# A change to a kernel

A Trainium2 kernel in raw Bass. Each change is traced through the code before it is run; then its result is given, and at the end why.

## The inputs

From the reference program:

~~~python
D_MODEL = 1024
BATCH = 1
SEQ = 1024
DEPTH = 1
DEC_BATCH = 8
DEC_SEQ = 4
PAST_LEN = 4096
PAGE_SIZE = 128
N_MIXERS = 2
N_HEADS = 16
Q_LORA = 384
KV_LORA = 256
QK_NOPE = 64
QK_ROPE = 32
V_HEAD = 64
QK_HEAD = QK_NOPE + QK_ROPE
ROPE_THETA = 10000.0
ATTN_SCALE = QK_HEAD ** -0.5
Q_BLOCK = 128
CONV_W = 3
D_FF = 2816
RMS_EPS = 1e-6
LN_EPS = 1e-5
DEEPNORM_ALPHA = (2 * DEPTH) ** 0.25
DEEPNORM_BETA = (8 * DEPTH) ** -0.25
kernel_name = "mla_shortconv_convffn_deepnorm_step"
_drawn_inputs = setup_inputs
def setup_inputs(seed: int = 0) -> dict:
    key = jax.random.key(seed)
    ks = jax.random.split(key, 24)
    n_pages = PAST_LEN // PAGE_SIZE
    n_used = DEC_BATCH * n_pages
    n_pool = (n_used * 5) // 4
    nrm = jax.random.normal
    f32 = jnp.float32
    page_table = jax.random.permutation(ks[6], n_pool)[:n_used].reshape(DEC_BATCH, n_pages).astype(jnp.int32)
    return {
        'x_prompt': nrm(ks[0], (BATCH, SEQ, D_MODEL), f32),
        'x_sample': nrm(ks[1], (DEC_BATCH, DEC_SEQ, D_MODEL), f32),
        'cache_kv_latent': nrm(ks[2], (n_pool, PAGE_SIZE, KV_LORA), f32),
        'cache_k_rope': nrm(ks[3], (n_pool, PAGE_SIZE, QK_ROPE), f32),
        'state_conv_b': nrm(ks[4], (DEC_BATCH, CONV_W - 1, D_MODEL), f32),
        'state_ffn_conv': nrm(ks[5], (DEPTH, DEC_BATCH, CONV_W - 1, 2 * D_FF), f32),
        'page_table': page_table,
        'w_a_down': nrm(ks[7], (D_MODEL, Q_LORA + KV_LORA + QK_ROPE), f32) * D_MODEL ** -0.5,
        'g_q_norm': 1.0 + 0.01 * nrm(ks[8], (Q_LORA,), f32),
        'g_kv_norm': 1.0 + 0.01 * nrm(ks[9], (KV_LORA,), f32),
        'w_a_uq': nrm(ks[10], (Q_LORA, N_HEADS * QK_HEAD), f32) * Q_LORA ** -0.5,
        'w_a_uk': nrm(ks[11], (KV_LORA, N_HEADS, QK_NOPE), f32) * KV_LORA ** -0.5,
        'w_a_uv': nrm(ks[12], (KV_LORA, N_HEADS, V_HEAD), f32) * (KV_LORA ** -0.5 * DEEPNORM_BETA),
        'w_a_out': nrm(ks[13], (N_HEADS * V_HEAD, D_MODEL), f32) * ((N_HEADS * V_HEAD) ** -0.5 * DEEPNORM_BETA),
        'w_b_in': nrm(ks[14], (D_MODEL, 3 * D_MODEL), f32) * D_MODEL ** -0.5,
        'w_b_conv': nrm(ks[15], (CONV_W, D_MODEL), f32) * CONV_W ** -0.5,
        'w_b_out': nrm(ks[16], (D_MODEL, D_MODEL), f32) * (D_MODEL ** -0.5 * DEEPNORM_BETA),
        'w_f_up': nrm(ks[17], (DEPTH, D_MODEL, 2 * D_FF), f32) * D_MODEL ** -0.5,
        'w_f_conv': nrm(ks[18], (DEPTH, CONV_W, 2 * D_FF), f32) * CONV_W ** -0.5,
        'b_f_conv': 0.01 * nrm(ks[19], (DEPTH, 2 * D_FF), f32),
        'w_f_down': nrm(ks[20], (DEPTH, D_FF, D_MODEL), f32) * (D_FF ** -0.5 * DEEPNORM_BETA),
        'ln_g': 1.0 + 0.01 * nrm(ks[21], (DEPTH, 2, D_MODEL), f32),
        'ln_b': 0.01 * nrm(ks[22], (DEPTH, 2, D_MODEL), f32),
    }
def setup_inputs(seed=0):
    import zlib
    import numpy as np
    out = dict(_drawn_inputs(seed))
    spreads = {}
    factors = {'cache_kv_latent': 7.324,
     'cache_k_rope': 8.0,
     'g_q_norm': 8.0,
     'g_kv_norm': 5.411,
     'b_f_conv': 8.0,
     'ln_g': 3.815,
     'ln_b': 3.844}
    for name, (base, spread) in spreads.items():
        noise = np.random.default_rng([zlib.crc32(name.encode()), seed]).standard_normal(out[name].shape)
        drawn = base * np.exp(spread * noise) if base else spread * noise
        out[name] = __import__('jax').numpy.asarray(drawn.astype(out[name].dtype))
    for name, factor in factors.items():
        out[name] = (out[name] * factor).astype(out[name].dtype)
    return out
~~~

## The kernel

This version passes the check below. Parts that the changes do not touch are left out, as marked.

~~~python
from contextlib import ExitStack
import numpy as np
import concourse.bass as bass
from concourse import mybir
F32 = mybir.dt.float32
F32R = mybir.dt.float32r
I32 = mybir.dt.int32
ALU = mybir.AluOpType
ACT = mybir.ActivationFunctionType
AXX = mybir.AxisListType.X
P = 128
D_MODEL = 1024
# ... lines 13 to 37 left out
TT = SEQ // P + 1
CH = TOK // 3
DOWN = Q_LORA + KV_LORA + ROPE
# ... lines 41 to 50 left out
def refined_rsqrt(nc, out, root, v, tmp, chain, settle):
    chain(nc.vector.reciprocal(out, root))
    settle()
    chain(nc.vector.tensor_tensor(tmp, out, out, ALU.mult))
    settle()
    chain(nc.vector.tensor_tensor(tmp, tmp, v, ALU.mult))
    settle()
    chain(nc.vector.tensor_scalar(tmp, tmp, -0.5, 1.5, ALU.mult, ALU.add))
    settle()
    chain(nc.vector.tensor_tensor(out, out, tmp, ALU.mult))
    settle()
# ... lines 62 to 84 left out
def project(nc, io, m, sem):
    ps = m.ps
    with ExitStack() as ctx:
        def sb(name, shape, dt=F32):
            return ctx.enter_context(nc.sbuf_tensor(name, shape, dt))
# ... lines 90 to 116 left out
        c_in, out_l = s("p_consts"), [s("lat_out0"), s("lat_out1")]
# ... lines 118 to 154 left out
        def _(pool):
# ... lines 156 to 159 left out
            pool.dma_start(gq[:, :], io["g_q_norm"].rearrange("(o n) -> o n", o=1).to_broadcast([P, Q_LORA])).then_inc(c_in, 16)
            pool.dma_start(gkv[:, :], io["g_kv_norm"].rearrange("(o n) -> o n", o=1).to_broadcast([P, KV_LORA])).then_inc(c_in, 16)
            pool.dma_start(key[:, :, :], io["rope_key"]).then_inc(c_in, 16)
            pool.dma_start(maskf[:, :], io["mask_diag"]).then_inc(c_in, 16)
            conv = io["w_f_conv"].rearrange("o j (c p) -> (o j c) p", p=P)
            pool.dma_start(cst[:, 0, :], conv[0:88, :]).then_inc(c_in, 16)
            pool.dma_start(cst[0:44, 1, :], conv[88:132, :]).then_inc(c_in, 16)
            pool.dma_start(cst[44:88, 1, :], io["b_f_conv"].rearrange("o (c p) -> (o c) p", p=P)).then_inc(c_in, 16)
            pool.dma_start(cst[:, 2:10, :], io["state_ffn_conv"].rearrange("o b r (c p) -> (o b r c) p", p=P)
                           .rearrange("(k r) p -> r k p", r=88)).then_inc(c_in, 16)
            m.w.split_hi(nc, pool, 0)
        @block.tensor
        def _(pe):
# ... lines 173 to 225 left out
            pe.wait_ge(c_in, 128)
# ... lines 227 to 277 left out
        def _(dve):
            n_chain = [0]
            def chain(ins):
                n_chain[0] += 1
                ins.then_inc(vch, 1)
            def settle():
                dve.wait_ge(vch, n_chain[0])
# ... lines 285 to 310 left out
            dve.wait_ge(c_in, 128)
            for t in range(TT):
# ... lines 313 to 316 left out
                nc.vector.tensor_scalar(mean[0:r, b, 0:1], ssq[0:r, b, 0:1], 1.0 / Q_LORA, RMS_EPS, ALU.mult, ALU.add)
                nc.vector.tensor_scalar(mean[0:r, b, 1:2], ssq[0:r, b, 1:2], 1.0 / KV_LORA, RMS_EPS, ALU.mult, ALU.add).then_inc(ms_ok, 1)
                x1, x2 = d[0:r, b, DOWN - 32:DOWN - 16], d[0:r, b, DOWN - 16:DOWN]
# ... lines 320 to 323 left out
                nc.vector.tensor_tensor(rt[0:r, 0, :], x1, cos, ALU.mult)
                nc.vector.tensor_tensor(rt[0:r, 1, :], x2, sin, ALU.mult)
                nc.vector.tensor_tensor(rt[0:r, 2, :], x1, sin, ALU.mult)
                chain(nc.vector.tensor_tensor(rt[0:r, 3, :], x2, cos, ALU.mult))
                settle()
                for at in (DOWN - ROPE, DOWN):
                    nc.vector.tensor_tensor(nrm[0:r, b, at:at + 16], rt[0:r, 0, :], rt[0:r, 1, :], ALU.subtract)
                    last = nc.vector.tensor_tensor(nrm[0:r, b, at + 16:at + 32], rt[0:r, 2, :], rt[0:r, 3, :], ALU.add)
                chain(last)
                dve.wait_ge(d_sd, t + 1)
                refined_rsqrt(nc, rstd[0:r, b, :], std[0:r, b, :], mean[0:r, b, :], corr[0:r, b, :], chain, settle)
                nc.vector.scalar_tensor_tensor(out=nrm[0:r, b, 0:Q_LORA], in0=d[0:r, b, 0:Q_LORA], scalar=rstd[0:r, b, 0:1],
                                               in1=gq[0:r, :], op0=ALU.mult, op1=ALU.mult)
                nc.vector.scalar_tensor_tensor(out=nrm[0:r, b, Q_LORA:Q_LORA + KV_LORA], in0=d[0:r, b, Q_LORA:Q_LORA + KV_LORA],
                                               scalar=rstd[0:r, b, 1:2], in1=gkv[0:r, :], op0=ALU.mult, op1=ALU.mult).then_inc(n_ok, 1)
# ... lines 339 to 345 left out
            chain(nc.vector.tensor_copy(m.cnew[:, 0:KV_LORA], lat))
            settle()
# ... lines 348 to 355 left out
class HeadWeights:
# ... lines 357 to 365 left out
    def load(self, sp, io, p):
        wq = io["w_a_uq"].rearrange("(k p) n -> p k n", p=P)
        for hh, to, n, at in ((0, 0, QK_HEAD, 0), (1, 0, ROPE, QK_HEAD + NOPE), (1, NOPE, NOPE, QK_HEAD)):
            sp.dma_start(self.q_staged[:, :, hh, to:to + n], wq[:, :, bass.ds(p * 2 * QK_HEAD + at, n)]).then_inc(self.staged, 16)
# ... lines 370 to 372 left out
    def split_hi(self, nc, pool, p):
# ... lines 374 to 376 left out
        for hh, rope in ((0, NOPE), (1, 0)):
            for at, to in ((rope + half, rope + ROPE), (rope, rope + ROPE + half)):
                last = nc.gpsimd.tensor_copy(q[:, :, hh, to:to + half], q[:, :, hh, at:at + half])
# ... lines 380 to 408 left out
def attend(nc, io, m, sem):
    ps = m.ps
    with ExitStack() as ctx:
        def sb(name, shape, dt=F32):
            return ctx.enter_context(nc.sbuf_tensor(name, shape, dt))
# ... lines 414 to 460 left out
        def _(pool):
            def pair(p, more):
                for kk in range(8):
# ... lines 464 to 470 left out
                    if kk == 1 and more:
# ... lines 472 to 478 left out
        def _(pe):
# ... lines 480 to 546 left out
            def values(p, kk, part):
                g, hh = kk // 2, kk % 2
                t = tp_before(2 * kk + 2)
                pe.wait_ge(th, p * TPU + t)
                pe.wait_ge(tl, p * TPU + t)
                pe.wait_ge(zero_ok, p * 8 + kk + 1)
                if hh == 0:
                    pe.wait_ge(os_ok, p * 4 + g)
                o = ps[:, 6, 0:2 * P]
                for j in range(part * (g + 1), (part + 1) * (g + 1)):
                    v = [a[:, j, hh * V_HEAD:hh * V_HEAD + P] for a in (v_hi, v_lo)]
                    last = mm3(o, v, [pt[:, hh, 0, j, :], pt[:, hh, 1, j, :]], hh == 0 and j == 0, hh == 1 and j == 2 * g + 1)
                if part == 0:
                    return
                last.then_inc(pv, 1)
                if hh == 1:
                    pe.wait_ge(rb_ok, p * NU + 4 * g + 4)
                    pe.wait_ge(of_ok, p * 4 + g)
                    for r in range(2):
                        last = nc.tensor.transpose(ps[:, 7, r * P:(r + 1) * P], rb[:, g % 2, r, :], m.ident[:, :])
                    last.then_inc(fin, 1)
            def pair(p):
                project_pair(p)
                pe.wait_ge(pj_dve, (p + 1) * len(PROJ_DVE))
                for n in range(NU + 1):
# ... lines 572 to 577 left out
                    if 3 <= n < NU - 1:
                        values(p, (n - 3) // 2, (n - 3) % 2)
                for kk in (NU // 2 - 2, NU // 2 - 1):
                    for part in range(2):
                        values(p, kk, part)
# ... lines 583 to 668 left out
        def _(dve):
# ... lines 670 to 676 left out
            def project_pair(p):
                for u, name in enumerate(PROJ):
# ... lines 679 to 682 left out
                    if name in Q_UNITS:
# ... lines 684 to 687 left out
                        nc.vector.tensor_tensor(qf[:, i % 2, :], src[:, 0:CH], tab[:, n, int(name[2]) * CH:int(name[2]) * CH + CH],
                                                ALU.mult).then_inc(qs_ok, 1)
# ... lines 690 to 721 left out
            def pt_lo(p, n):
                g, hh, r = UNITS[n]
                for j, (c, w) in enumerate(spans(2 * g + r)):
                    t = tp_before(n) + j
                    dve.wait_ge(th, p * TPU + t + 1)
                    dst = slice(c // P, (c + w) // P), slice(r * P, (r + 1) * P)
                    lo(pt[:, hh, 1, dst[0], dst[1]], ps[:, 4 + t % 2, 0:w].rearrange("p (k c) -> p k c", c=P),
                       pt[:, hh, 0, dst[0], dst[1]]).then_inc(tl, 1)
            def o_done(p, g):
                dve.wait_ge(os_ok, p * 4 + g + 1)
                dve.wait_ge(fin, p * 4 + g + 1)
                nc.vector.tensor_tensor(m.ot[:, bass.ds(p, 1), g * 2 * P:(g + 1) * 2 * P].rearrange("p o c -> p (o c)"),
                                        os_[:, :], ps[:, 7, 0:2 * P], ALU.mult).then_inc(of_ok, 1)
            def pair(p, more):
                project_pair(p)
                row_max(p, 0)
                for n in range(NU + 1):
                    if n + 1 < NU:
                        row_max(p, n + 1)
                    if n >= 1:
                        inverse(p, n - 1)
                        pt_lo(p, n - 1)
                    if n >= 7 and n % 4 == 3:
                        o_done(p, n // 4 - 1)
                    if n == 7 and more:
# ... lines 747 to 755 left out
            pair(pairs - 1, False)
NG = N_PAGES // 4
STEPS = NG + 1
SLOTS = 4
TILES = [(0, 0), (0, 1), (1, 0), (1, 1), (0, None), (1, None)]
def decode(nc, io, m, sem):
    ps = m.ps
    with ExitStack() as ctx:
        def sb(name, shape, dt=F32):
            return ctx.enter_context(nc.sbuf_tensor(name, shape, dt))
        c_st = sb("c_stage", [P, SLOTS, 2, 4, KV_LORA])
        r_st = sb("r_stage", [P, SLOTS, 2, 4, ROPE])
        ch = sb("c_halves", [P, 2, 2, 4, 2 * KV_LORA], F32R)
        rh = sb("r_halves", [P, 2, 2, 4, 4 * ROPE], F32R)
        ct = [[sb(f"ct_{n}{i}", [P, 2, KC, 4 * P], F32R) for n in ("hi", "lo")] for i in range(2)]
        rt = sb("rt", [4 * ROPE, 2, 2, 4 * P], F32R)
        sq_hi, sq_lo = sb("sq_hi", [P, 2, KC, 192], F32R), sb("sq_lo", [P, 2, KC, 192], F32R)
        sr = sb("sq_rope", [4 * ROPE, 2, 192], F32R)
        sq_f, sr_f = sb("sq_now", [P, KC, 2, 64]), sb("sq_rope_now", [ROPE, 2, 64])
        qrs = sb("q_rope_rotated", [ROPE, DEC_BATCH, H * DEC_SEQ])
        s_new = sb("scores_new", [P, N_SAMPLE])
        prob = sb("d_probs", [P, 2, 4 * P])
        pt = sb("d_probs_t", [P, 2, 4, 2, P], F32R)
        o = sb("o_quads", [P, 2, 2 * KV_LORA])
        on = sb("o_normed", [P, 2, KV_LORA])
        tmp = sb("o_tmp", [P, 2, KV_LORA])
# ... lines 782 to 788 stand in the diff
        s = sem
        c_in = [s(f"c_in{i}") for i in range(SLOTS)]
        zr = s("d_zeros")
        hi_ok, lo_ok, rh_ok, ro_ok = s("c_hi_ok"), s("c_lo_ok"), s("r_hi_ok"), s("r_ok")
        sq_a, sq_ok = s("sq_hi_ok"), s("sq_ok")
        tr, tr_a, tr_d = s("ct_psum"), s("ct_act"), s("ct_dve")
        sc, sm, fr, nm, ex = s("d_scores"), s("d_masked"), s("d_fresh"), s("d_max"), s("d_exp")
        pt_ps, pt_a, pt_d = s("d_pt_psum"), s("d_pt_hi"), s("d_pt_lo")
        pv, al_ok, o_ok = s("d_pv"), s("alpha_ok"), s("o_ok")
        ld_ok, li_ok, lb_ok, tm_ok, on_ok = s("ld_ok"), s("li_ok"), s("lb_ok"), s("tm_ok"), s("on_ok")
        fo_ps, fo_a, fo_d = s("fo_psum"), s("fo_act"), s("fo_done")
        wv_in, uv, sf_ok = s("wv_in"), s("uv_psum"), s("sq_now_ok")
        LOADS = 16 * (2 * 4 + 1)
        pairs = DEC_BATCH // 2
        block = ctx.enter_context(nc.Block())
        @block.sync
        def _(sp):
            def load(n, slot):
                sp.dma_start(r_st[:, slot, :, :, :], m.rope_rows[bass.ds(n * SLOTS + slot, 1)]
                             .rearrange("o p b j c -> p (o b) j c")).then_inc(c_in[slot], 16)
                for b in range(2):
                    for j in range(4):
                        page = sp.value_load(m.pages[0:1, bass.ds(n * SLOTS * 8 + (slot * 8 + b * 4 + j), 1)])
                        sp.dma_start(c_st[:, slot, b, j, :], io["cache_kv_latent"][bass.ds(page, 1)]
                                     .rearrange("o p c -> p (o c)")).then_inc(c_in[slot], 16)
            for slot in range(SLOTS):
# ... lines 815 to 822 left out
            sp.wait_ge(tr, before * len(TILES))
            sp.wait_ge(lo_ok, before)
            sp.dma_start(wuv, io["w_a_uv"].rearrange("(k p) h d -> p k (h d)", p=P)).then_inc(wv_in, 16)
        @block.gpsimd
        def _(pool):
            def rope_lo(q, x):
                slot, i = x % SLOTS, x % 2
                pool.wait_ge(rh_ok, q * NG + x + 1)
                for k in (1, 3):
                    last = nc.gpsimd.tensor_tensor(rh[:, i, :, :, k * ROPE:(k + 1) * ROPE], r_st[:, slot, :, :, :],
                                                   f32(rh[:, i, :, :, 0:ROPE]), ALU.subtract)
                last.then_inc(ro_ok, 1)
            def latent_lo(q, x):
                slot, i = x % SLOTS, x % 2
                pool.wait_ge(hi_ok, q * NG + x + 1)
                for b in range(2):
                    last = nc.gpsimd.tensor_tensor(ch[:, i, b, :, KV_LORA:2 * KV_LORA], c_st[:, slot, b, :, :],
                                                   f32(ch[:, i, b, :, 0:KV_LORA]), ALU.subtract)
                last.then_inc(lo_ok, 1)
            with pool.Fori(0, pairs) as q:
                rope_lo(q, 0)
                for x in range(NG):
                    if x + 1 < NG:
                        rope_lo(q, x + 1)
                    latent_lo(q, x)
# ... lines 848 to 857 stand in the diff
                    for j in range(4):
                        src = c_st[:, slot, b, j, k * P:(k + 1) * P] if k is not None else f32(rh[:, i, b, j, :])
                        last = nc.tensor.transpose(ps[:, u % 3, j * P:(j + 1) * P], src, m.ident[:, :])
                    last.then_inc(tr, 1)
            def read(q, x, u):
                if u < 0:
                    x, u = x - 1, u + len(TILES)
                if x >= 0:
                    pe.wait_ge(tr_a, (q * NG + x) * len(TILES) + u + 1)
                    pe.wait_ge(tr_d, (q * NG + x) * 4 + min(u + 1, 4))
                else:
                    pe.wait_ge(tr_a, q * NG * len(TILES))
                    pe.wait_ge(tr_d, q * NG * 4)
            def mm(o, ws, xs, first, last):
                nc.tensor.matmul(o, ws[0], xs[0], start=first, stop=False)
                nc.tensor.matmul(o, ws[0], xs[1], start=False, stop=False)
                return nc.tensor.matmul(o, ws[1], xs[0], start=False, stop=last)
            def scores(q, step):
                if step >= 2:
                    pe.wait_ge(ex, q * STEPS + step - 1)
                else:
                    pe.wait_ge(ex, q * STEPS)
                if step == 0:
                    pe.wait_ge(sf_ok, q + 1)
                    pe.wait_ge(sm, q)
# ... lines 883 to 897 left out
            def transposes(q, step):
                pe.wait_ge(ex, q * STEPS + step + 1)
                pe.wait_ge(pt_a, q * STEPS + step)
                pe.wait_ge(pt_d, q * STEPS + step)
                if step == 0:
                    pe.wait_ge(fo_d, 2 * q)
                    last = nc.tensor.transpose(ps[0:N_SAMPLE, 5, 0:P], prob[:, 0, 0:N_SAMPLE], m.ident[:, :])
                else:
                    for j in range(4):
                        last = nc.tensor.transpose(ps[:, 5, j * P:(j + 1) * P], prob[:, step % 2, j * P:(j + 1) * P], m.ident[:, :])
                last.then_inc(pt_ps, 1)
            def values(q, step):
                i, x = step % 2, step - 1
                pe.wait_ge(pt_a, q * STEPS + step + 1)
                pe.wait_ge(pt_d, q * STEPS + step + 1)
                if step:
                    pe.wait_ge(lo_ok, q * NG + x + 1)
                pe.wait_ge(o_ok, 2 * (q * STEPS + step))
                for b in range(2):
                    if step == 0:
                        last = nc.tensor.matmul(ps[:, 6 + b, :], pt[0:N_SAMPLE, i, 0, b, :], m.cnew[:, :], start=True, stop=True)
                    else:
                        for j in range(4):
                            last = nc.tensor.matmul(ps[:, 6 + b, :], pt[:, i, j, b, :], ch[:, x % 2, b, j, :], start=j == 0, stop=j == 3)
                    last.then_inc(pv, 1)
# ... lines 923 to 932 stand in the diff
                values(q, STEPS - 1)
                if more:
                    tiles(q + 1, 0)
                pe.wait_ge(on_ok, q + 1)
                pe.wait_ge(pt_a, (q + 1) * STEPS)
                pe.wait_ge(pt_d, (q + 1) * STEPS)
                for b in range(2):
                    for k in range(KC):
                        c = (2 * b + k) * P
                        last = nc.tensor.transpose(ps[:, 5, c:c + P], on[:, b, k * P:(k + 1) * P], m.ident[:, :])
                last.then_inc(fo_ps, 1)
            scores(0, 0)
            tiles(0, 0)
            with pe.Fori(0, pairs - 1) as q:
                pair(q, True)
            pair(pairs - 1, False)
            pe.wait_ge(wv_in, 16)
            pe.wait_ge(fo_d, 2 * pairs)
            pe.wait_ge(tr_a, pairs * NG * len(TILES))
            for p in range(PAIRS):
                for k in range(KC):
                    last = nc.tensor.matmul(ps[:, 0, p * 64:(p + 1) * 64], wuv[:, k, p * P:(p + 1) * P],
                                            olt[:, k, 2 * p:2 * p + 2, :].rearrange("p h t -> p (h t)"), start=k == 0, stop=k == KC - 1)
            last.then_inc(uv, 1)
        @block.scalar
        def _(act):
            def copy(out, in_):
                return nc.scalar.activation(out, in_, ACT.Copy)
            def queries(q):
                act.wait_ge(sc, q * STEPS)
# ... lines 963 to 969 left out
            def exp(q, step):
                i = step % 2
                act.wait_ge(nm, q * STEPS + step + 1)
                if step >= 2:
                    act.wait_ge(pt_ps, q * STEPS + step - 1)
                    act.wait_ge(ld_ok, q * STEPS + step - 1)
                else:
                    act.wait_ge(pt_ps, q * STEPS)
                    act.wait_ge(ld_ok, q * STEPS)
                src, w = (s_new[:, :], N_SAMPLE) if step == 0 else (ps[:, 3 + i, :], 4 * P)
                if step:
                    nc.scalar.activation(al[:, i:i + 1], neg[:, 1 - i:2 - i], ACT.Exp, bias=neg[:, i:i + 1], scale=-1.0)
                nc.scalar.activation(prob[:, i, 0:w], src, ACT.Exp, bias=neg[:, i:i + 1],
                                     accum_out=rs[:, i:i + 1]).then_inc(ex, 1)
            def tiles(q, x):
                i = x % 2
                for u, (b, k) in enumerate(TILES):
                    act.wait_ge(tr, (q * NG + x) * len(TILES) + u + 1)
                    dst = ct[i][0][:, b, k, :] if k is not None else rt[:, i, b, :]
                    copy(dst, ps[0:dst.shape[0], u % 3, :]).then_inc(tr_a, 1)
            def pt_hi(q, step):
                act.wait_ge(pt_ps, q * STEPS + step + 1)
                act.wait_ge(pv, 2 * (q * STEPS + (step - 1 if step >= 2 else 0)))
# ... lines 993 to 997 left out
            def rope_hi(q, x):
                slot, i = x % SLOTS, x % 2
                act.wait_ge(c_in[slot], (q * 2 + x // SLOTS + 1) * LOADS)
# ... lines 1001 to 1006 left out
            def latent_hi(q, x):
                slot, i = x % SLOTS, x % 2
                act.wait_ge(c_in[slot], (q * 2 + x // SLOTS + 1) * LOADS)
                act.wait_ge(lo_ok, q * NG + (x - 1 if x >= 2 else 0))
                act.wait_ge(pv, 2 * (q * STEPS + (x if x >= 2 else 0)))
# ... lines 1012 to 1014 left out
            def pair(q, more):
                for step in range(1, STEPS):
                    if step > 1:
                        tiles(q, step - 1)
# ... lines 1019 to 1022 left out
                    if more and step == NG:
                        rope_hi(q + 1, 0)
                    exp(q, step)
                if more:
                    queries(q + 1)
                pt_hi(q, STEPS - 1)
                if more:
                    exp(q + 1, 0)
                    tiles(q + 1, 0)
# ... lines 1032 to 1039 left out
            tiles(0, 0)
# ... lines 1041 to 1047 left out
        def _(dve):
# ... lines 1049 to 1052 left out
                lo(sq_lo[:, :, :, 64:128], sq_f[:, :, :, :].rearrange("p k b c -> p b k c"), sq_hi[:, :, :, 64:128])
                for k in (2, 3):
                    last = lo(sr[k * ROPE:(k + 1) * ROPE, :, 64:128], sr_f[:, :, :], sr[0:ROPE, :, 64:128])
                last.then_inc(sq_ok, 1)
            def spread(dst, src):
                for b in range(2):
                    for half in range(2):
                        last = nc.vector.tensor_copy(dst[half * 64:(half + 1) * 64, b:b + 1], src[b * 64:(b + 1) * 64, :])
                return last
            def row_max(q, step):
                i, at = step % 2, q * STEPS + step
                dve.wait_ge(sc, at + 1)
                dve.wait_ge(ex, q * STEPS + max(step - 1, 0))
                if step == 0:
                    nc.vector.tensor_tensor(s_new[:, :], ps[:, 3, 0:N_SAMPLE],
                                            m.mask_new[:, bass.ds(q, 1), :].rearrange("p o c -> p (o c)"), ALU.add).then_inc(sm, 1)
                    dve.wait_ge(sm, q + 1)
                    nc.vector.tensor_reduce(neg[:, 0:1], s_new[:, :], axis=AXX, op=ALU.max, negate=True).then_inc(nm, 1)
                else:
                    nc.vector.tensor_reduce(fresh[:, :], ps[:, 3 + i, :], axis=AXX, op=ALU.max, negate=True).then_inc(fr, 1)
                    dve.wait_ge(fr, q * NG + step)
                    nc.vector.tensor_tensor(neg[:, i:i + 1], neg[:, 1 - i:2 - i], fresh[:, :], ALU.min).then_inc(nm, 1)
            def denominators(q, step):
                i, at = step % 2, q * STEPS + step
                dve.wait_ge(ex, at + 1)
# ... lines 1078 to 1091 stand in the diff
            def pt_lo(q, step):
                dve.wait_ge(pt_a, q * STEPS + step + 1)
                i = step % 2
                if step == 0:
                    lo(pt[0:N_SAMPLE, i, 0, :, 64:P], ps[0:N_SAMPLE, 5, 0:P].rearrange("p (b c) -> p b c", b=2),
                       pt[0:N_SAMPLE, i, 0, :, 0:64]).then_inc(pt_d, 1)
                else:
                    lo(pt[:, i, :, :, 64:P], ps[:, 5, :].rearrange("p (j b c) -> p j b c", j=4, b=2),
                       pt[:, i, :, :, 0:64]).then_inc(pt_d, 1)
            def update(q, step):
                if step:
                    dve.wait_ge(al_ok, q * NG + step)
                else:
                    dve.wait_ge(on_ok, q)
                for b in range(2):
                    dve.wait_ge(pv, 2 * (q * STEPS + step) + b + 1)
                    if step == 0:
# ... lines 1109 to 1115 stand in the diff
                    nc.vector.memset(f32(a[:, b, :, 0:64]), 0.0)
                    nc.vector.memset(f32(a[:, b, :, 128:192]), 0.0)
            nc.vector.memset(f32(sr[:, :, 0:64]), 0.0)
            nc.vector.tensor_tensor(qrs[:, :, :], m.qr[:, 0, :, :], m.qr[:, 1, :, :], ALU.add)
            nc.vector.memset(f32(sr[:, :, 128:192]), 0.0).then_inc(zr, 1)
# ... lines 1121 to 1135 stand in the diff
                dve.wait_ge(ld_ok, (q + 1) * STEPS)
                nc.vector.reciprocal(linv[:, :], ld[:, i:i + 1]).then_inc(li_ok, 1)
                dve.wait_ge(li_ok, q + 1)
                spread(li_b, linv[:, :]).then_inc(lb_ok, 1)
                dve.wait_ge(lb_ok, q + 1)
                dve.wait_ge(o_ok, 2 * (q + 1) * STEPS)
                dve.wait_ge(fo_ps, q)
                for b in range(2):
                    last = nc.vector.tensor_scalar(on[:, b, :], o[:, b, 0:KV_LORA], li_b[:, b:b + 1], None, ALU.mult)
                last.then_inc(tm_ok, 1)
                dve.wait_ge(tm_ok, q + 1)
                for b in range(2):
                    last = nc.vector.scalar_tensor_tensor(out=on[:, b, :], in0=o[:, b, KV_LORA:2 * KV_LORA], scalar=li_b[:, b:b + 1],
                                                          in1=on[:, b, :], op0=ALU.mult, op1=ALU.add)
                last.then_inc(on_ok, 1)
                if more:
                    denominators(q + 1, 0)
                    tiles(q + 1, 0)
                dve.wait_ge(fo_a, q + 1)
                for b in range(2):
                    nc.vector.tensor_tensor(olt[:, :, :, bass.ds((2 * q + b) * DEC_SEQ, DEC_SEQ)],
                                            ps[:, 5, b * 2 * P:(b + 1) * 2 * P].rearrange("p (k c) -> p k c", k=KC)[:, :, 0:64]
                                            .rearrange("p k (h t) -> p k h t", t=DEC_SEQ),
                                            tmp[:, b, :].rearrange("p (k c) -> p k c", k=KC)[:, :, 0:64]
                                            .rearrange("p k (h t) -> p k h t", t=DEC_SEQ), ALU.add).then_inc(fo_d, 1)
# ... lines 1161 to 1163 left out
            tiles(0, 0)
# ... lines 1165 to 1167 left out
def layer_norm_rows(nc, dve, z, r, n, stats, mv, var, std, rstd, tmp, chain, settle, std_wait, var_ok):
    for h in range(2):
        chain(nc.vector.bn_stats(stats[0:r, h * 6:(h + 1) * 6], z[h]))
    settle()
    chain(nc.vector.bn_aggr(mv[0:r, :], stats[0:r, :]))
    settle()
    nc.vector.tensor_scalar(var[0:r, :], mv[0:r, 1:2], LN_EPS, None, ALU.add).then_inc(var_ok, 1)
    dve.wait_ge(var_ok, n + 1)
    dve.wait_ge(std_wait, n + 1)
    refined_rsqrt(nc, rstd[0:r, :], std[0:r, :], var[0:r, :], tmp[0:r, :], chain, settle)
def mix(nc, io, m, sem):
    ps = m.ps
    with ExitStack() as ctx:
        def sb(name, shape, dt=F32):
            return ctx.enter_context(nc.sbuf_tensor(name, shape, dt))
# ... lines 1183 to 1186 left out
        gb = sb("ln1_gb", [P, 2, D_MODEL])
# ... lines 1188 to 1192 left out
        c_in = s("m_consts")
        w_hi, w_lo = s("wo_hi_ok"), s("wo_lo_ok")
        o_hi, o_lo = s("o_hi_ok"), s("o_lo_ok")
        mm_ps, z_ok, var_ok, std_ok, n_ok, g_ok, x1 = s("mix_psum"), s("z_ok"), s("var_ok"), s("std_ok"), s("z_normed"), s("z_scaled"), s("x1_ok")
        tr, t_hi, t_lo = s("x1t_psum"), s("x1t_hi"), s("x1t_lo")
        vch = s("m_chain")
        block = ctx.enter_context(nc.Block())
        def cols(t):
            return slice(t * P, t * P + rows(t))
        @block.sync
        def _(sp):
            def load_x(t):
                src = io["x_prompt"][0, t * P:(t + 1) * P, :] if t < TT - 1 else io["x_sample"].rearrange("b t d -> (b t) d")
                sp.dma_start(x[0:rows(t), t % 2, :], src).then_inc(x_in[t % 2], 16)
            for k in range(KD):
                if k >= 2:
                    sp.wait_ge(w_lo, k - 1)
                sp.dma_start(wst[:, k % 2, :], io["w_a_out"][k * P:(k + 1) * P, :]).then_inc(w_in[k % 2], 16)
            load_x(0)
            load_x(1)
            for k, name in enumerate(("ln_g", "ln_b")):
                sp.dma_start(gb[:, k, :], io[name][0, 0:1, :].to_broadcast([P, D_MODEL])).then_inc(c_in, 16)
            for t in range(2, TT):
                sp.wait_ge(z_ok, t - 1)
                load_x(t)
# ... lines 1218 to 1224 stand in the diff
                pool.wait_ge(g_ok, t + 1)
                nc.gpsimd.tensor_tensor(z[0:r, t % 3, :], z[0:r, t % 3, :], gb[0:r, 1, :], ALU.add).then_inc(x1, 1)
        @block.tensor
        def _(pe):
            def out_proj(t):
                r, b = rows(t), 2 * (t % 2)
                pe.wait_ge(o_hi, t + 1)
                pe.wait_ge(o_lo, t + 1)
                if t >= 2:
                    pe.wait_ge(z_ok, t - 1)
                for half in range(2):
                    c = slice(512 * half, 512 * half + 512)
                    for k in range(KD):
                        if t == 0 and half == 0:
                            pe.wait_ge(w_lo, k + 1)
                        out = ps[0:r, b + half, :]
                        nc.tensor.matmul(out, m.athi[:, k, cols(t)], whi[:, k, c], start=k == 0, stop=False)
                        nc.tensor.matmul(out, m.athi[:, k, cols(t)], wlo[:, k, c], start=False, stop=False)
                        last = nc.tensor.matmul(out, m.atlo[:, k, cols(t)], whi[:, k, c], start=False, stop=k == KD - 1)
                last.then_inc(mm_ps, 1)
            def transposes(t):
                r = rows(t)
                pe.wait_ge(x1, t + 1)
                for half in range(2):
                    u = 2 * t + half
# ... lines 1250 to 1289 left out
        def _(dve):
            count = [0]
            def chain(ins):
                count[0] += 1
                ins.then_inc(vch, 1)
            def settle():
                dve.wait_ge(vch, count[0])
# ... lines 1297 to 1303 left out
                    u = 2 * t + half
                    dve.wait_ge(t_hi, u + 1)
                    src = ps[:, 4 + u % 4, :].rearrange("p (k c) -> p k c", k=4)[:, :, 0:rows(t)]
                    k4 = slice(4 * half, 4 * half + 4)
                    lo(m.atlo[:, k4, cols(t)], src, m.athi[:, k4, cols(t)]).then_inc(t_lo, 1)
            split_o(0)
            for k in range(KD):
                dve.wait_ge(w_hi, k + 1)
                lo(wlo[:, k, :], wst[:, k % 2, :], whi[:, k, :]).then_inc(w_lo, 1)
            split_o(1)
            split_o(2)
            for t in range(TT):
                r = rows(t)
                if t + 3 < TT:
                    split_o(t + 3)
                dve.wait_ge(mm_ps, t + 1)
                dve.wait_ge(x_in[t % 2], 16 * (t // 2 + 1))
                if t >= 3:
                    dve.wait_ge(tr, 2 * (t - 2))
                nc.vector.scalar_tensor_tensor(out=z[0:r, t % 3, :], in0=x[0:r, t % 2, :], scalar=ALPHA,
                                               in1=ps[0:r, 2 * (t % 2):2 * (t % 2) + 2, :].rearrange("p a c -> p (a c)"),
                                               op0=ALU.mult, op1=ALU.add).then_inc(z_ok, 1)
                dve.wait_ge(z_ok, t + 1)
                layer_norm_rows(nc, dve, [z[0:r, t % 3, h * 512:(h + 1) * 512] for h in range(2)], r, t, stats, mv, var, std, rstd, tmp,
                                chain, settle, std_ok, var_ok)
# ... lines 1329 to 1334 stand in the diff
ITERS = FT // 2
UP = 12
DN = KD * 3
def ffn(nc, io, m, sem):
    ps = m.ps
    with ExitStack() as ctx:
        def sb(name, shape, dt=F32):
            return ctx.enter_context(nc.sbuf_tensor(name, shape, dt))
        ust = sb("up_stage", [P, 2, KD, P])
        u_hi = [sb(f"up_hi{i}", [P, KD, P], F32R) for i in range(4)]
        u_lo = [sb(f"up_lo{i}", [P, KD, P], F32R) for i in range(4)]
        dst = sb("down_stage", [P, 2, D_MODEL])
        d_hi, d_lo = sb("down_hi", [P, 2, D_MODEL], F32R), sb("down_lo", [P, 2, D_MODEL], F32R)
        u = [sb(f"conv_in{i}", [P, UW]) for i in range(2)]
        v = [sb(f"conv_out{i}", [P, UW]) for i in range(2)]
        a_hi, a_lo = sb("gated_hi", [P, 2, TOK], F32R), sb("gated_lo", [P, 2, TOK], F32R)
        cwi = sb("conv_now", [P, 4, 2, 2])
        s = sem
        u_in = [s("up_in0"), s("up_in1")]
        d_in = [s("down_in0"), s("down_in1")]
        us_hi, us_lo, ds_hi, ds_lo = s("up_split_hi"), s("up_split_lo"), s("down_split_hi"), s("down_split_lo")
        up, ev, dn, add = s("up_psum"), s("up_copied"), s("down_psum"), s("down_added")
        cw_ok, st, hs, c1, c2, cv = s("conv_now_ok"), s("states_in"), s("states_out"), s("conv_1"), s("conv_2"), s("conv_done")
        sl, pd, ah, al = s("silu_ok"), s("gated_ok"), s("gated_hi_ok"), s("gated_lo_ok")
        z_ok = s("f_zeros")
# ... lines 1360 to 1439 left out
        def _(pe):
# ... lines 1441 to 1456 left out
            def down(n):
# ... lines 1458 to 1460 left out
                pe.wait_ge(al, 2 * n + 2)
                for unit in range(DN):
                    d, c = unit // 3, unit % 3
                    if unit >= 4:
                        pe.wait_ge(add, DN * n + unit - 3)
                    else:
                        pe.wait_ge(add, DN * n)
# ... lines 1468 to 1482 left out
        def _(act):
            def piece(n, pc, first):
# ... lines 1485 to 1501 left out
                act.wait_ge(al, 2 * n + j)
# ... lines 1503 to 1527 left out
        def _(dve):
# ... lines 1529 to 1533 left out
            def conv(n, pc):
                i, j = pc % 2, pc // 2
                dve.wait_ge(c1, 4 * n + pc + 1)
                nc.vector.scalar_tensor_tensor(out=v[i][:, 0:CW], in0=u[i][:, 1:UW - 1], scalar=cwi[:, 1, i, j:j + 1], in1=v[i][:, 0:CW],
                                               op0=ALU.mult, op1=ALU.add).then_inc(c2, 1)
                dve.wait_ge(c2, 4 * n + pc + 1)
                nc.vector.scalar_tensor_tensor(out=v[i][:, 0:CW], in0=u[i][:, 0:UW - 2], scalar=cwi[:, 0, i, j:j + 1], in1=v[i][:, 0:CW],
                                               op0=ALU.mult, op1=ALU.add).then_inc(cv, 1)
            def gated(n, j):
                dve.wait_ge(sl, 2 * n + j + 1)
                nc.vector.tensor_tensor(v[0][:, 0:CW], v[0][:, 0:CW], v[1][:, 0:CW], ALU.mult).then_inc(pd, 1)
# ... lines 1545 to 1548 left out
                last.then_inc(al, 1)
            def adds(n, units=range(DN)):
                for unit in units:
# ... lines 1552 to 1554 left out
                    nc.vector.tensor_tensor(y, y, ps[:, 4 + unit % 4, 0:CH], ALU.add).then_inc(add, 1)
            def iteration(n, first, last):
                if not first:
                    dve.wait_ge(al, 2 * n)
# ... lines 1559 to 1591 left out
def final(nc, io, m, sem):
    ps = m.ps
    with ExitStack() as ctx:
        def sb(name, shape, dt=F32):
            return ctx.enter_context(nc.sbuf_tensor(name, shape, dt))
        y = sb("y", [P, TT, D_MODEL])
        gb = sb("ln2_gb", [P, 2, D_MODEL])
# ... lines 1599 to 1603 left out
        c_in = s("f_consts")
        tr, var_ok, std_ok, rs_ok = s("y_psum"), s("f_var_ok"), s("f_std_ok"), s("f_rstd_ok")
        n_ok, g_ok, y_ok, y_out = s("y_normed"), s("y_scaled"), s("y_ok"), s("y_out")
# ... lines 1607 to 1611 left out
        def _(sp):
            for k, name in enumerate(("ln_g", "ln_b")):
                sp.dma_start(gb[:, k, :], io[name][0, 1:2, :].to_broadcast([P, D_MODEL])).then_inc(c_in, 16)
# ... lines 1615 to 1657 left out
        def _(pool):
            pool.wait_ge(c_in, 32)
            for t in range(TT - 1):
                r = rows(t)
                pool.wait_ge(g_ok, t + 1)
                nc.gpsimd.tensor_tensor(y[0:r, t, :], y[0:r, t, :], gb[0:r, 1, :], ALU.add).then_inc(y_ok, 1)
        @block.vector
        def _(dve):
            count = [0]
            def chain(ins):
                count[0] += 1
                ins.then_inc(vch, 1)
            def settle():
                dve.wait_ge(vch, count[0])
            def moments(t):
# ... lines 1673 to 1676 left out
                chain(last)
                settle()
                chain(nc.vector.bn_aggr(mv[0:r, t, :], stats[0:r, t, :]))
                settle()
                nc.vector.tensor_scalar(var[0:r, t:t + 1], mv[0:r, t, 1:2], LN_EPS, None, ALU.add).then_inc(var_ok, 1)
            def inverse_std(t):
                r, c = rows(t), slice(t, t + 1)
                dve.wait_ge(std_ok, t + 1)
                refined_rsqrt(nc, rstd[0:r, c], std[0:r, c], var[0:r, c], tmp[0:r, c], chain, settle)
                nc.vector.scalar_tensor_tensor(out=shift[0:r, c], in0=mv[0:r, t, 0:1], scalar=-1.0, in1=rstd[0:r, c],
                                               op0=ALU.mult, op1=ALU.mult).then_inc(rs_ok, 1)
            def scale(t):
                r = rows(t)
                dve.wait_ge(n_ok, t + 1)
                nc.vector.tensor_tensor(y[0:r, t, :], y[0:r, t, :], gb[0:r, 0, :], ALU.mult).then_inc(g_ok, 1)
            dve.wait_ge(c_in, 32)
# ... lines 1693 to 1702 left out
            dve.wait_ge(g_ok, TT)
            dve.wait_ge(y_ok, TT - 1)
            nc.vector.tensor_tensor(y[0:r, t, :], y[0:r, t, :], gb[0:r, 1, :], ALU.add).then_inc(y_ok, 1)
# ... lines 1706 to 1709 left out
        def sb(name, shape, dt=F32):
            return ctx.enter_context(nc.sbuf_tensor(name, shape, dt))
# ... lines 1712 to 1782 left out
~~~

## The check

Each version is built for the chip and then run in the instruction-level simulator with its race detector on. The run must end, and the outputs must be finite and agree with the reference within bounds. A version can fail by a data race, a semaphore race, a deadlock, NaN or inf, wrong values, a read of memory that it has not written, or a refusal by the build. The simulator fills memory that was never written with NaN and refuses most reads of bytes that still belong to an earlier tile.

## Change 1, to the kernel above

~~~diff
--- before.py
+++ after.py
@@ -782,7 +782,7 @@
         neg, fresh = sb("neg_run_max", [P, 2]), sb("neg_new_max", [P, 1])
         rs, al = sb("row_sums", [P, 2]), sb("alpha", [P, 2])
         ld = sb("denoms", [P, 2])
-        al_b, li_b = sb("alpha_rows", [P, 2]), sb("inv_rows_b", [P, 2])
+        al_b, li_b = sb("alpha_rows", [P, 2, 2]), sb("inv_rows_b", [P, 2])
         linv = sb("inv_denoms", [P, 1])
         olt = sb("o_latent", [P, KC, H, N_SAMPLE])
         wuv = c_st[:, 0, :, :, :].rearrange("p b j c -> p (b j c)").rearrange("p (k n) -> p k n", k=KC)
@@ -848,10 +848,12 @@
         @block.tensor
         def _(pe):
             side = (slice(64, 192), slice(0, 128))
-            def tiles(q, x):
+            def tiles(q, x, old=None):
                 slot, i = x % SLOTS, x % 2
                 pe.wait_ge(c_in[slot], (q * 2 + x // SLOTS + 1) * LOADS)
                 for u, (b, k) in enumerate(TILES):
+                    if u == 3 and old is not None:
+                        values(q, old)
                     read(q, x, u - 3)
                     if k is None:
                         pe.wait_ge(ro_ok, q * NG + x + 1)
@@ -923,10 +925,10 @@
             def pair(q, more):
                 for step in range(1, STEPS):
                     if step > 1:
-                        tiles(q, step - 1)
+                        tiles(q, step - 1, old=step - 2)
                     transposes(q, step - 1)
                     scores(q, step)
-                    values(q, step - 1)
+                values(q, STEPS - 2)
                 transposes(q, STEPS - 1)
                 if more:
                     scores(q + 1, 0)
@@ -1078,14 +1080,16 @@
                 if step == 0:
                     nc.vector.tensor_copy(ld[:, 0:1], rs[:, 0:1]).then_inc(ld_ok, 1)
                 else:
-                    dve.wait_ge(o_ok, 2 * at)
+                    dve.wait_ge(o_ok, 2 * (at - 1))
                     dve.wait_ge(ld_ok, at)
-                    spread(al_b, al[:, i:i + 1]).then_inc(al_ok, 1)
+                    spread(al_b[:, i, :], al[:, i:i + 1]).then_inc(al_ok, 1)
                     nc.vector.scalar_tensor_tensor(out=ld[:, i:i + 1], in0=ld[:, 1 - i:2 - i], scalar=al[:, i:i + 1],
                                                    in1=rs[:, i:i + 1], op0=ALU.mult, op1=ALU.add).then_inc(ld_ok, 1)
-            def tiles(q, x):
+            def tiles(q, x, old=None):
                 i = x % 2
                 for u, (b, k) in enumerate(TILES):
+                    if u == 3 and old is not None:
+                        update(q, old)
                     if k is not None:
                         dve.wait_ge(tr_a, (q * NG + x) * len(TILES) + u + 1)
                         lo(ct[i][1][:, b, k, :], ps[:, u % 3, :], ct[i][0][:, b, k, :]).then_inc(tr_d, 1)
@@ -1109,7 +1113,7 @@
                         nc.vector.tensor_copy(o[:, b, :], ps[:, 6 + b, :]).then_inc(o_ok, 1)
                     else:
                         dve.wait_ge(o_ok, 2 * (q * STEPS + step) + b)
-                        nc.vector.scalar_tensor_tensor(out=o[:, b, :], in0=o[:, b, :], scalar=al_b[:, b:b + 1],
+                        nc.vector.scalar_tensor_tensor(out=o[:, b, :], in0=o[:, b, :], scalar=al_b[:, step % 2, b:b + 1],
                                                        in1=ps[:, 6 + b, :], op0=ALU.mult, op1=ALU.add).then_inc(o_ok, 1)
             for a in (sq_hi, sq_lo):
                 for b in range(2):
@@ -1121,15 +1125,14 @@
             def pair(q, more):
                 for step in range(1, STEPS):
                     if step > 1:
-                        tiles(q, step - 1)
+                        tiles(q, step - 1, old=step - 2)
                     pt_lo(q, step - 1)
                     row_max(q, step)
-                    update(q, step - 1)
                     denominators(q, step)
+                update(q, STEPS - 2)
+                pt_lo(q, STEPS - 1)
                 if more:
                     row_max(q + 1, 0)
-                pt_lo(q, STEPS - 1)
-                if more:
                     queries(q + 1)
                 update(q, STEPS - 1)
                 i = (STEPS - 1) % 2
@@ -1218,7 +1221,7 @@
         @block.gpsimd
         def _(pool):
             pool.wait_ge(c_in, 32)
-            for t in range(TT):
+            for t in range(TT - 1):
                 r = rows(t)
                 pool.wait_ge(n_ok, t + 1)
                 nc.gpsimd.tensor_tensor(z[0:r, t % 3, :], z[0:r, t % 3, :], gb[0:r, 0, :], ALU.mult).then_inc(g_ok, 1)
@@ -1329,6 +1332,11 @@
                 nc.vector.tensor_scalar(z[0:r, t % 3, :], z[0:r, t % 3, :], mv[0:r, 0:1], rstd[0:r, :],
                                         ALU.subtract, ALU.mult).then_inc(n_ok, 1)
                 dve.wait_ge(n_ok, t + 1)
+                if t == TT - 1:
+                    dve.wait_ge(c_in, 32)
+                    nc.vector.tensor_tensor(z[0:r, t % 3, :], z[0:r, t % 3, :], gb[0:r, 0, :], ALU.mult).then_inc(g_ok, 1)
+                    dve.wait_ge(g_ok, TT)
+                    nc.vector.tensor_tensor(z[0:r, t % 3, :], z[0:r, t % 3, :], gb[0:r, 1, :], ALU.add).then_inc(x1, 1)
                 if t >= 1:
                     x1_t(t - 1)
             x1_t(TT - 1)
~~~

### Trace

1. The diff, hunk by hunk.
   - `al_b` grows from [P, 2] to [P, 2, 2].
   - PE `tiles` takes `old` and calls `values(q, old)` at u == 3.
   - PE `pair` passes `old=step - 2`, drops the per-step `values`, and adds `values(q, STEPS - 2)` after the loop.
   - `denominators` waits `o_ok` for `2 * (at - 1)` and writes `al_b[:, i, :]`.
   - DVE `tiles` calls `update(q, old)` at u == 3.
   - `update` reads `al_b[:, step % 2, b:b + 1]`.
   - DVE `pair` moves `update` and puts `pt_lo(q, STEPS - 1)` before `row_max(q + 1, 0)`.
   - In `mix`, the Pool loop stops at TT - 1. DVE does the last tile's gain and bias and increments `g_ok` and `x1`.

2. Sizes. `al_b` gains 8 bytes per partition. `al_b[:, i, :]` is [P, 2], so `dst[half * 64:..., b:b + 1]` in `spread` stays in bounds. `al_b[:, step % 2, b:b + 1]` is a [P, 1] scalar.

3. `al_b` lifetime, with NG = 8 and STEPS = 9 (PAST_LEN 4096 over 128-row pages gives 32 pages). For q = 0, `denominators(3)` writes slot 1 after `o_ok` >= 4. That count means updates 0 and 1 are done, and update 1 was slot 1's last reader. `denominators(8)` waits for 14, so updates 0 to 6 are done; it writes slot 0 while update 7, still to come, reads slot 1. For q = 1, step 1, the wait is 18, so all of pair 0 is finished. `update(s)` waits `al_ok` >= q * 8 + s, raised by the last copy of its own `spread`. This is ordered.

4. Does the delayed `values` deadlock? PE now runs T(0), S(1); tiles(1) with V(0) inside; T(1), S(2); up to tiles(7) with V(6); T(7), S(8); V(7); T(8).
   - V(0) needs `pt_a` and `pt_d` >= 1. DVE issues `pt_lo(0)` in step 1, before its tiles(1).
   - DVE's tiles(1) handles u = 0, 1, 2, which PE has transposed before V(0), and then update(0) waits `pv` 1 and 2. PE reaches u = 3 after V(0) without needing update(0).
   - V(6) waits `o_ok` >= 12, updates 0 to 5. Update 5 sits in DVE's tiles(6), already passed.
   - V(6) also needs `lo_ok` >= 6, latent x = 5, from Pool.
   No cycle appears in the printed waits. ACT's lines 1019 to 1022 are left out.

5. Is the pt slot freed in time? `pt_hi(8)` waits `pv` >= 14, V(0) to V(6); V(6) is in tiles(7). `pt_hi(2)` waits 2, V(0), which sits in tiles(1). Slot 0 is therefore not overwritten early, and the wait can be met.

6. `ch` slot: `latent_hi(x)` waits `pv` >= 2 * x for q = 0, so V(x - 1), the reader of data x - 2, is finished. For x = 7 that is V(6). PE reaches V(6) with x = 5's halves, so the dependency runs backwards only.

7. PSUM. V writes banks 6 and 7 and waits for all earlier updates through `o_ok`. Tiles use banks 0 to 2; u = 3 reuses bank 0 only after `read(q, x, 0)`, which still follows the inserted call. Scores use banks 3 and 4, guarded by `ex`. Bank 5 is guarded by `pt_a` and `pt_d`, and at step 0 also by `fo_d`. The Trainium skill warns that two engines in one bank and quadrant collide; these waits keep them apart.

8. The tail of a pair. DVE: denominators(8), update(7), pt_lo(8), row_max(q + 1, 0), queries, update(8). PE: V(7), T(8), S(q + 1, 0), then V(8). update(7) needs V(7), which needs `pt_a` and `pt_d` 8, already given in step 8. pt_lo(8) needs T(8) through ACT, ahead of S(q + 1, 0). V(8) needs `pt_d` 9, now issued before row_max. For the last pair `values(STEPS - 1)` follows the same way. Closed on the printed lines.

9. `mix`, TT = 9. Pool handles tiles 0 to 7. For tile 7 it multiplies with `.then_inc(g_ok, 1)`, then `pool.wait_ge(g_ok, t + 1)` asks for 8, then it adds with `.then_inc(x1, 1)`. DVE at t = 8 waits `n_ok` >= 9 and `c_in` >= 32, then multiplies with `.then_inc(g_ok, 1)`. Operands: z and gb are both in SBUF and start at partition 0, legal for DVE. gb is covered by `c_in`.

10. Must Pool's tile 7 multiplication be complete before DVE's `g_ok` increment? Before its gain, DVE's waits in iteration 8, besides `c_in`, are:
    - `mm_ps` 9 and `x_in`;
    - `tr` >= 12, which covers transposes of tiles 0 to 5;
    - `z_ok`, `var_ok`, `std_ok`, the chain, and `n_ok` 9, the last from DVE itself.
    `x1_t(6)` ran at the end of iteration 7 and waits `t_hi`, so tile 6's x1 is done. `x1_t(7)`, the first printed DVE wait that depends on Pool's tile 7, is issued after the new block. So `g_ok` may stand at 7 when DVE adds one, making 8. Pool's wait for 8 is then met by DVE's tile 8 rather than by Pool's own multiplication.

11. The same question for `x1`. DVE waits `dve.wait_ge(g_ok, TT)`, 9, which proves Pool's tile 7 multiplication but not its addition. `x1` may be 7 when DVE raises it to 8. PE's `pe.wait_ge(x1, t + 1)` for tile 7 asks for 8, so it can pass on tile 8's increment while Pool is still adding into z slot 1. In `final`, the comparable last-tile code has `dve.wait_ge(y_ok, TT - 1)` before its own `y_ok` increment; no matching wait on `x1` stands in `mix`.

12. Could an unseen order close step 10? PE's interleaving of out_proj(8) with transposes(7), and ACT's placing of std(8) against the tile 7 copy, lie in lines 1250 to 1289. If either put tile 7's transposes first, `mm_ps` 9 or `std_ok` 9 would carry the order. The printed lines do not show it, and out_proj waits only for `z_ok` of t - 2, which suggests it runs ahead.

13. The decode reordering closes by counts. The exposed place is the two-producer use of `g_ok` and `x1` in `mix`: two engines increment with nothing printed ordering them against the waits for 8. The forecast is a semaphore race, ahead of the data race on z slot 1 that it permits; the remaining doubt is the unprinted PE and ACT order.

Verdict before the run: it fails with a semaphore race (chance of passing: 24 in 100).

### Result

The version failed with a semaphore race.

~~~text
SemaphoreRace: DVE (I-8866) increments semaphore 203:z_scaled from 8 to 9 and is not ordered after Pool (I-7903)'s wait for it >= 8, which can be met by Pool (I-7901) (incremented it to 8) and also by this update: on hardware the wait may pass after either.
~~~

## Trying a fix

Step 10 found this: DVE (I-8866) is the tile 8 gain and Pool (I-7903) the tile 7 bias, whose wait for `z_scaled` >= 8 counts Pool (I-7901). The gain needs `g_ok` >= 8 first. Step 11's `x1` slip needs `x1` >= 8 before the last bias.

~~~diff
--- before.py
+++ after.py
@@ -1335,6 +1335,8 @@
                 if t == TT - 1:
                     dve.wait_ge(c_in, 32)
+                    dve.wait_ge(g_ok, TT - 1)
                     nc.vector.tensor_tensor(z[0:r, t % 3, :], z[0:r, t % 3, :], gb[0:r, 0, :], ALU.mult).then_inc(g_ok, 1)
                     dve.wait_ge(g_ok, TT)
+                    dve.wait_ge(x1, TT - 1)
                     nc.vector.tensor_tensor(z[0:r, t % 3, :], z[0:r, t % 3, :], gb[0:r, 1, :], ALU.add).then_inc(x1, 1)
                 if t >= 1:
~~~

Before DVE's own increments, only Pool can bring `g_ok` and `x1` to 8, so each DVE increment now follows all those that the waits for 8 count. Pool's tile 7 needs only `n_ok` 8 and `c_in` 32, neither of which depends on the last DVE block, so the new waits close no cycle. No space is added. The remaining risk is a fault hidden behind this one, in the reordered decode or in the left-out ACT lines. Chance of passing: 90 in 100.

The patched version passed the check.

The run confirms that the two waits end the reported race and that no other fault shows in the simulator; the patched version was not run on a chip. The patch cures the fault. It gives up the overlap of DVE's last gain with Pool's gain of tile 7, and of DVE's last bias with Pool's bias of tile 7; DVE's last gain may still overlap Pool's bias of tile 7. No run tested the `x1` wait or the decode hunks alone. In `final`, `dve.wait_ge(y_ok, TT - 1)` already guards the like place.

## Why change 1 failed

The rule that decides the case is that an increment left out of a wait's count that could also meet the wait must be ordered after that wait, or after the increments that the wait counts. It comes from the message and from how the check treats a wait for at least a count. Before the change, Pool alone raised `g_ok` and `x1` in `mix`, so its queue kept both counts in order.

On a chip, an early pass would let Pool start its addition before its multiplication has finished. The cores that read are the ones that wrote the same partitions, and the Trainium skill (GPSIMD Engine Reference) says that a core starts the next instruction as soon as it finishes its share of the one before, so harm from this pair is unclear.

The trace in hindsight. The forecast was right. Steps 9 and 10 decided it. Step 9 holds, and so does the conclusion of step 10, but step 10 is wrong to call `x1_t(7)` the first printed DVE wait that depends on Pool's tile 7: `dve.wait_ge(g_ok, TT)` comes earlier, as step 11 uses. That wait stands after DVE's gain, so it does not order the gain's increment. Step 12 is wrong that out_proj waits only for `z_ok`: the printed lines also wait for `o_hi` and `o_lo`. Steps 12 and 13 left open whether PE's and ACT's unprinted order might close it; the result settles that it does not for `g_ok`. Step 11's second fault, on `x1`, is not named by the message, so in the failing version it was not run to a verdict; the patched version orders it with `dve.wait_ge(x1, TT - 1)`. The decode closings in steps 3 to 8 agree with the patched version, which leaves those hunks unchanged, as far as the simulator goes. Step 4 noted ACT lines left out.

To carry over. When some trips of a loop, here the last, move to another engine but keep the loop's semaphores, check that the new engine's increment is ordered after every earlier wait on the same counter, or after the increments which that wait counts, including the old engine's waits on its own count.
